# A change to a kernel

A Trainium2 kernel in Tile. Each change is traced through the code before it is run; then its result is given, and at the end why.

## The inputs

From the reference program:

~~~python
D_MODEL = 1024
BATCH = 1
SEQ = 1024
DEPTH = 1
CHUNK = 64
EPS = 1e-6
SSD_WIDTH = D_MODEL
SSD_HEAD_DIM = 64
SSD_HEADS = SSD_WIDTH // SSD_HEAD_DIM
SSD_GROUPS = 2
SSD_STATE = 128
SSD_CONV = 4
SSD_XBC = SSD_WIDTH + 2 * SSD_GROUPS * SSD_STATE
SC_WIDTH = D_MODEL
SC_GROUPS = 16
SC_CONV = 3
MIX_WIDTH = SSD_WIDTH + SC_WIDTH
IN_SIZES = (SSD_WIDTH, SSD_XBC, SSD_HEADS, SC_WIDTH, SC_WIDTH, SC_WIDTH)
IN_COLS = SSD_WIDTH + SSD_XBC + SSD_HEADS + 3 * SC_WIDTH
FFN_HIDDEN = 2816
FFN_CONV = 3
DT_MIN = 0.001
DT_MAX = 0.1
kernel_name = "hybrid_ssd_shortconv_adaln_block"
_first_inputs = setup_inputs
_narrow_inputs = setup_inputs
~~~

The reference program's inputs, by name, type and shape:

~~~text
x: float32 [1, 1024, 1024]
c: float32 [1, 1024]
w_ada: float32 [1, 1024, 6144]
b_ada: float32 [1, 6144]
norm1_w: float32 [1, 1024]
w_in: float32 [1, 1024, 5648]
ssd_conv_w: float32 [1, 4, 1536]
ssd_conv_b: float32 [1, 1536]
dt_bias: float32 [1, 16]
a_log: float32 [1, 16]
d_skip: float32 [1, 16]
ssd_norm_w: float32 [1, 1024]
sc_conv_w: float32 [1, 3, 1024]
sc_norm_w: float32 [1, 1024]
w_out: float32 [1, 2048, 1024]
norm2_w: float32 [1, 1024]
w_up: float32 [1, 1024, 5632]
ffn_conv_w: float32 [1, 3, 5632]
ffn_conv_b: float32 [1, 5632]
w_down: float32 [1, 2816, 1024]
final_norm_w: float32 [1024]
~~~

## The kernel

This version passes the check below. Parts that the changes do not touch are left out, as marked.

~~~python
from contextlib import ExitStack
import numpy as np
import concourse.bass as bass
import concourse.tile as tile
from concourse import mybir
from concourse._compat import with_exitstack
F32 = mybir.dt.float32
F32R = mybir.dt.float32r
I32 = mybir.dt.int32
AF = mybir.ActivationFunctionType
ALU = mybir.AluOpType
P = 128
T = 1024
D = 1024
ND = D // P
NT = T // P
NH = 16
HD = 64
NF = 22
EPS = 1e-6
CH = NT * NH
V_N1, V_CW, V_CB, V_SW, V_SN, V_YN, V_N2 = 0, 8, 56, 68, 92, 100, 108
V_FW, V_FB, V_C, V_BA = 116, 248, 292, 300
NV = 348
C_ID, C_CC, C_IN, C_SU, C_ON, C_SEL, C_SI = 0, 128, 256, 384, 512, 640, 672
NC = 688
@with_exitstack
def block_kernel(ctx: ExitStack, tc: tile.TileContext, x, crow, w_adat, w_m, w_z, w_dt,
                 w_out, w_up, w_down, vecs, rows, fnw, consts, out):
    nc = tc.nc
    PSUM = bass.MemoryType.PSUM
    left, right = "left", "right"
    pc = ctx.enter_context(tc.tile_pool(name="pc", bufs=1, side=left))
    ph = tc.alloc_tile_pool(name="ph", bufs=32, side=left)
    pw = tc.alloc_tile_pool(name="pw", bufs=4, side=left)
    pt = tc.alloc_tile_pool(name="pt", bufs=4, side=left)
    psm = ctx.enter_context(tc.tile_pool(name="psm", bufs=2, side=right))
    pd = ctx.enter_context(tc.tile_pool(name="pd", bufs=1, space=bass.MemoryType.DRAM))
    pg = ctx.enter_context(tc.tile_pool(name="pg", bufs=2, space=PSUM))
    ps = ctx.enter_context(tc.tile_pool(name="ps", bufs=4, space=PSUM))
    uid = [0]
    def nm(s):
        uid[0] += 1
        return f"{s}{uid[0]}"
    def big():
        return pg.tile([P, T], F32, tag="pg", name=nm("pg"))
    def bank():
        return ps.tile([P, 512], F32, tag="ps", name=nm("ps"))
    def hhalf(dt=F32R):
        return ph.tile([P, 512], dt, tag="H", name=nm("H"))
    def hpage():
        return hhalf(), hhalf()
    def small(dt=F32):
        return psm.tile([P, 512], dt, tag="sm", name=nm("sm"))
    def tpage(dt=F32):
        return pt.tile([P, T], dt, tag="T", name=nm("T"))
    def halves(page):
        return page[:, 0:512], page[:, 512:]
    def rawpage():
        return pw.tile([P, 1024], F32, tag="raw", bufs=3, name=nm("raw"))
    vec = pc.tile([P, NV], F32, name="vec")
    cst = pc.tile([P, NC], F32, name="cst")
    rw = pc.tile([P, 3, NH], F32, name="rw")
    ident = cst[:, C_ID:C_ID + P]
    ones = cst[:, C_ON:C_ON + P]
    def col(i):
        return vec[:, i:i + 1]
    def rsqrt(src, n, inv, space=None):
        def t_():
            return space.pop() if space else pc.tile([P, n], F32, tag=f"rs{n}", bufs=8,
                                                     name=nm("rs"))
# ... lines 72 to 86 left out
        return y
    def split(hi, lo, src, scale=None, eng=None):
        if scale is None:
            nc.scalar.activation(hi, src, AF.Copy)
            (eng or nc.vector).tensor_tensor(lo, src, hi.bitcast(F32), op=ALU.subtract)
        else:
            nc.scalar.activation(hi, src, AF.Copy, scale=scale)
            nc.vector.scalar_tensor_tensor(lo, src, scale, hi.bitcast(F32), op0=ALU.mult,
                                           op1=ALU.subtract)
    def mm3(o, ah, al, bh, bl, start, stop):
        nc.tensor.matmul(o, ah, bh, start=start, stop=False)
        nc.tensor.matmul(o, ah, bl, start=False, stop=False)
        nc.tensor.matmul(o, al, bh, start=False, stop=stop)
    def gemm_ct(w, hT, lT):
        o = big()
        wh = w[0].rearrange("p (k c) -> p k c", c=P)
        wl = w[1].rearrange("p (k c) -> p k c", c=P)
        for hf in range(2):
            s = slice(hf * 512, hf * 512 + 512)
            for k in range(ND):
                mm3(o[:, s], wh[:, k, :], wl[:, k, :], hT[k][hf], lT[k][hf],
                    k == 0, k == ND - 1)
        return o
    def load_w(src, fold=None, pool=None):
        raw = rawpage()
        nc.sync.dma_start(raw, src)
        if fold is not None:
            r2 = raw.rearrange("p (k c) -> p k c", c=512)
            nc.vector.tensor_tensor(r2, r2, fold.unsqueeze(1).to_broadcast([P, 2, 512]),
                                    op=ALU.mult)
        pool = pool or pw
        h = pool.tile([P, 1024], F32R, tag="wh", bufs=None if pool is pw else 2, name=nm("wh"))
        l = pool.tile([P, 1024], F32R, tag="wl", bufs=None if pool is pw else 2, name=nm("wl"))
        split(h, l, raw)
        return h, l
    def crow_in(t):
        nc.sync.dma_start(t, crow.partition_broadcast(P))
        nc.scalar.activation(t, t, AF.Silu)
        return t
    def mod_tile(name):
        return pc.tile([P, ND], F32, name=name)
    def mod_sum(t, sec, k, cr, raw=None):
        raw = rawpage() if raw is None else raw
        nc.sync.dma_start(raw, w_adat[sec * ND + k])
        nc.vector.scalar_tensor_tensor(raw, raw, 1.0, cr, op0=ALU.mult, op1=ALU.mult,
                                       accum_out=t[:, k:k + 1])
    def mod_shift(t, k, n, sec):
        b = V_BA + sec * ND + k
        nc.vector.tensor_tensor(t[:, k:k + n], t[:, k:k + n], vec[:, b:b + n], op=ALU.add)
    def mod_scale(t, k, n, sec, nv):
        mod_shift(t, k, n, sec)
        nc.vector.scalar_tensor_tensor(t[:, k:k + n], t[:, k:k + n], 1.0,
                                       vec[:, nv + k:nv + k + n], op0=ALU.add, op1=ALU.mult)
    def gate_out(t, sec):
        mod_shift(t, 0, ND, sec)
        o = bank()
        nc.tensor.transpose(o[:ND, 0:P], t, ident)
        gt = pc.tile([ND, P], F32, tag="gt", name=nm("gt"))
        nc.scalar.activation(gt, o[:ND, 0:P], AF.Copy)
        gd = pd.tile([D], F32, name=nm("gd"))
        nc.sync.dma_start(gd.rearrange("(k p) -> k p", p=P), gt)
        return gd
    px = tc.alloc_tile_pool(name="px", bufs=1, side=right)
    X = px.tile([P, NT, D], F32, name="X")
    a1 = tc.alloc_tile_pool(name="a1", bufs=1, side=left)
    ssq = pc.tile([P, NT], F32, name="ssq")
    A1c, sh1 = mod_tile("A1c"), mod_tile("sh1")
    b1p = mod_tile("b1p")
    def bcpage():
        return a1.tile([P, T], F32, tag="BC", bufs=4, name=nm("bc"))
    def mod1(k):
        mod_sum(A1c, 1, k, cr, bcpage())
        nc.vector.tensor_scalar(A1c[:, k:k + 1], A1c[:, k:k + 1], b1p[:, k:k + 1], col(V_N1 + k),
                                op0=ALU.add, op1=ALU.mult)
        mod_sum(sh1, 0, k, cr, bcpage())
        nc.gpsimd.tensor_tensor(sh1[:, k:k + 1], sh1[:, k:k + 1], col(V_BA + k), op=ALU.add)
    def xload(q):
        for c in range(q * 4, q * 4 + 4):
            nc.sync.dma_start(X[:, c, :], x[c * P:(c + 1) * P, :])
    def xnorm(q):
        for c in range(q * 4, q * 4 + 4):
            junk = a1.tile([P, D], F32, tag="seg", bufs=2, name=nm("junk"))
# ... lines 169 to 183 left out
    nc.sync.dma_start(vec, vecs)
    nc.gpsimd.tensor_scalar(b1p, vec[:, V_BA + ND:V_BA + 2 * ND], 1.0, None, op0=ALU.add)
    xnorm(0)
    mod1(0)
# ... lines 188 to 195 left out
    def gpart(j, k, q):
        s = slice(q * 512, q * 512 + 512)
        ks = slice(k * P, (k + 1) * P)
        mm3(g8[j][:, s], w8[j][0][:, ks], w8[j][1][:, ks], hT[k][q], lT[k][q],
            k == 0, k == ND - 1)
    for k in range(ND):
# ... lines 202 to 204 left out
        for q in range(2):
            s = slice(q * 512, q * 512 + 512)
            o = bank()
            for i in range(4):
                nc.tensor.transpose(o[:, i * P:(i + 1) * P],
# ... lines 210 to 214 left out
        if k == 0:
# ... lines 216 to 218 left out
            wdr = a1.tile([P, ND, NH], F32, tag="cb", bufs=2, name="wdr")
# ... lines 220 to 222 left out
    for k in range(ND):
        for q in range(2):
            gpart(1, k, q)
    odt = [bank(), bank()]
    for k in range(ND):
        for q in range(2):
# ... lines 229 to 233 left out
    px = tc.alloc_tile_pool(name="px2", bufs=4, side=right, reuse_waits="tile")
    def xquarter(dt=F32):
        return px.tile([P, 4, 512], dt, tag="xq", name=nm("xq"))
    xq = [[xquarter(), xquarter()] for g in range(2)]
    def xv(c, g):
        return xq[g][c // 4][:, c % 4, :]
    dts = a1.tile([2 * NH, T], F32, tag="seg", bufs=2, name="dts")
    for hf in range(2):
        nc.vector.tensor_copy(dts[:, hf * 512:hf * 512 + 512], odt[hf][:2 * NH, :])
    o = bank()
    for c in range(NT):
        nc.tensor.matmul(o[:, c * NH:(c + 1) * NH], dts[:, c * P:(c + 1) * P],
                         cst[:2 * NH, C_SI:C_SI + NH], start=True, stop=True)
    def sm(name):
        return pc.tile([P, CH], F32, name=name)
    def hb(a):
        return a.unsqueeze(1).to_broadcast([P, NT, NH])
    def v3(a):
        return a.rearrange("p (c h) -> p c h", h=NH)
    dt, ccv, Ein, Dec, Cd = sm("dt"), sm("ccv"), sm("Ein"), sm("Dec"), sm("Cd")
    aneg = pc.tile([P, NH], F32, name="aneg")
# ... lines 255 to 272 left out
    nc.vector.tensor_tensor(v3(ac), v3(dt), hb(aneg), op=ALU.mult)
    o = bank()
    for i, cc in enumerate((C_CC, C_IN, C_SU, C_ON)):
        nc.tensor.matmul(o[:, i * P:(i + 1) * P], cst[:, cc:cc + P], ac, start=True, stop=True)
    nc.vector.tensor_copy(ccv, o[:, 0:P])
    ncv = sm("ncv")
    nc.vector.tensor_scalar(ncv, o[:, 0:P], -1.0, None, op0=ALU.mult)
    for i, d in ((1, Ein), (2, Dec), (3, Cd)):
        nc.scalar.activation(d, o[:, i * P:(i + 1) * P], AF.Exp)
    o = bank()
    nc.tensor.transpose(o[:, 0:P], ccv, ident)
    nc.scalar.activation(ccT, o[:, 0:P], AF.Copy)
    ccd = pd.tile([CH * P], F32, name="ccd")
    nc.sync.dma_start(ccd.rearrange("(p t) -> p t", t=P), ccT)
    B = [None, None]
    Cm = [None, None]
    def to_time(t, j):
        for q in range(2):
            o = bank()
            for i in range(4):
                c = q * 4 + i
                nc.tensor.transpose(o[:, i * P:(i + 1) * P], t[:, c * P:(c + 1) * P], ident)
            nc.scalar.activation(xq[j // 4][q][:, :, j % 4 * P:(j % 4 + 1) * P],
                                 o.rearrange("p (c d) -> p c d", d=P), AF.Copy)
    late = []
    def flush():
        while late:
            late.pop(0)()
# ... lines 301 to 317 left out
    NQ = NF // 2
    tdn = [[pd.tile([P, T], F32, name=f"tdn{i}{q}") for q in range(2)] for i in range(NQ)]
    def sub(o, i0, i1, eng=None):
        (eng or nc.vector).tensor_tensor(o, i0, i1, op=ALU.subtract)
    def combine(i, src, dst, pages):
        pages0 = pages
        if i % 2 == 0 or pages:
            pages = pages or [a1.tile([P, T], F32, tag="seg", bufs=2, name=nm("cmb")) for q in range(2)]
            (a, c), (b, d) = [halves(t) for t in pages]
            io = [(t, slice(0, T), q) for q, t in enumerate(pages)]
        else:
            a, b, c = [a1.tile([P, 512], F32, tag="st", bufs=3, name=nm("cmb")) for q in range(3)]
            d = a1.tile([P, 512], F32, tag="xd", bufs=1, name=nm("cmb"))
            io = [(t, slice(h * 512, h * 512 + 512), q) for t, h, q in
                  ((a, 0, 0), (b, 0, 1), (d, 1, 1), (c, 1, 0))]
        for t, s, q in io:
            nc.sync.dma_start(t, src[q][:, s])
        eng = nc.gpsimd if pages0 else None
        sub(a, b, a, eng)
        sub(b, d, b)
        sub(d, d, a, eng)
        sub(c, c, d)
        for t, s, q in io:
            nc.sync.dma_start(dst[q][:, s], t)
    tout = [[pd.tile([P, T], F32, name=f"tout{i}{q}") for q in range(2)] for i in range(8)]
    cmb = list(range(NQ + 8))
    tmv = [[pd.tile([P, T], F32, name=f"tmv{k}{q}") for q in range(2)] for k in range(4)]
    def whole(o, k, q):
        nc.vector.tensor_tensor(o, hT[k][q].bitcast(F32), lT[k][q].bitcast(F32), op=ALU.add)
    def combine_h(k):
        a, b = halves(tpage())
        c, d = small(), small()
        whole(a, k, 1)
# ... lines 351 to 359 left out
    def combine_w(i, pages=None):
        w, t = (w_out, tout[i]) if i < 8 else (w_down, tdn[i - 8])
        m = i if i < 8 else i - 8
        combine(i, [w[0, m], w[1, m]], t, pages)
    g1, g2 = mod_tile("g1"), mod_tile("g2")
    NCMB = (1, 1, 2, 1, 2, 1, 2, 1, 2, 1)
    for n, j in enumerate((10, 11, 0, 1, 2, 3, 4, 5, 6, 7)):
        g = gemm_ct(load_w(w_m[j]), hT, lT)
        flush()
        xbc(j, g)
        for i in [cmb.pop(0) for _ in range(NCMB[n])]:
            combine_w(i)
        if n in (1, 3, 5, 7):
            combine_h(n // 2)
    state = [None, None]
    def ssd(c, g):
        cs = slice(c * P, (c + 1) * P)
        xg = xv(c, g)
        i0 = c * NH + g * 8
        seg = a1.tile([P, 8, P], F32, tag="seg", bufs=2, name=nm("seg"))
        nc.sync.dma_start(seg.rearrange("p h t -> p (h t)"),
                          ccd[i0 * P:(i0 + 8) * P].partition_broadcast(P))
        nc.vector.tensor_tensor(seg, seg, ccv[:, i0:i0 + 8].unsqueeze(2).to_broadcast([P, 8, P]),
                                op=ALU.min)
        for h in range(8):
            nc.scalar.activation(seg[:, h, :], seg[:, h, :], AF.Exp,
                                 bias=ncv[:, i0 + h:i0 + h + 1])
        o = bank()
        nc.tensor.matmul(o[:, 0:P], B[g][:, cs], Cm[g][:, cs], start=True, stop=True)
        nc.tensor.transpose(o[:, P:2 * P], B[g][:, cs], ident)
        cb = a1.tile([P, P], F32, tag="cb", bufs=2, name=nm("cb"))
        nc.vector.tensor_tensor(cb, o[:, 0:P], cst[:, C_IN:C_IN + P], op=ALU.mult)
        bt = a1.tile([P, P], F32, tag="bt", bufs=2, name=nm("bt"))
        nc.scalar.activation(bt, o[:, P:2 * P], AF.Copy)
        nc.vector.tensor_tensor(seg, seg, cb.unsqueeze(1).to_broadcast([P, 8, P]),
                                op=ALU.mult)
        def hv(a):
            return a.rearrange("p (h d) -> p h d", d=HD)
        def hc(a):
            return a[:, i0:i0 + 8].unsqueeze(2).to_broadcast([P, 8, HD])
        xd = a1.tile([P, 512], F32, tag="xd", bufs=1, name=nm("xd"))
        nc.vector.tensor_tensor(hv(xd), hv(xg), hc(dt), op=ALU.mult)
        y = bank()
        for h in range(8):
            nc.tensor.matmul(y[:, h * HD:(h + 1) * HD], seg[:, h, :],
                             xd[:, h * HD:(h + 1) * HD], start=True, stop=True)
        nc.gpsimd.tensor_tensor(hv(xg), hv(xg),
                                rw[:, 2, g * 8:g * 8 + 8].unsqueeze(2).to_broadcast(
                                    [P, 8, HD]), op=ALU.mult)
        nc.vector.tensor_tensor(xg, y, xg, op=ALU.add)
        if c > 0:
            yo = bank()
            nc.tensor.matmul(yo, Cm[g][:, cs], state[g], start=True, stop=True)
            tp = small()
            nc.vector.tensor_tensor(hv(tp), hv(yo), hc(Ein), op=ALU.mult)
            nc.vector.tensor_tensor(xg, xg, tp, op=ALU.add)
        if c < NT - 1:
            dx = small()
            nc.gpsimd.tensor_tensor(hv(dx), hv(xd), hc(Dec), op=ALU.mult)
            so = bank()
            nc.tensor.matmul(so, bt, dx, start=True, stop=True)
            ns = a1.tile([P, 512], F32, tag="st", bufs=3, name=nm("st"))
            if c == 0:
                nc.scalar.activation(ns, so, AF.Copy)
            else:
                nc.gpsimd.tensor_tensor(hv(ns), hv(state[g]), hc(Cd), op=ALU.mult)
                nc.vector.tensor_tensor(ns, so, ns, op=ALU.add)
            state[g] = ns
    flush()
    npage = [0]
    cur = [None]
    pv = [None]
    wts = {}
    def w_half():
        if cur[0] is None:
            n = npage[0]
            npage[0] += 1
            pool, nb = (pv[0], 1) if pv[0] and n % 5 == 4 else (pw, None)
            h, l = [pool.tile([P, 1024], F32R, tag=t, bufs=nb, name=nm(t)) for t in ("wh", "wl")]
            cur[0] = (h[:, 512:], l[:, 512:])
            return h[:, 0:512], l[:, 0:512]
        r, cur[0] = cur[0], None
        return r
    def prep(p, srcs, s3_tile, two, sums, early=None):
        rg, rv = rawpage(), rawpage()
        W = wts[p] = {}
        nc.sync.dma_start(rg, srcs[0])
        nc.sync.dma_start(rv, srcs[1])
        a11, a12 = halves(rg)
        a21, a22 = halves(rv)
        s3 = []
        def sp(name, src, eng=early):
            def f():
                W[name] = w_half()
                split(W[name][0], W[name][1], src if src is not None else s3[0], eng=eng)
            return f
        def sub3():
            s3.append(s3_tile())
            sums.tensor_tensor(s3[0], a11, a21, op=ALU.subtract)
        def tt(o, i0, i1, op):
            return lambda: sums.tensor_tensor(o, i0, i1, op=op)
        first = [sp("A11", a11, None)] + ([sp("A12", a12, None)] if two else [])
        rest = [sub3, tt(a21, a21, a22, ALU.add), tt(a11, a21, a11, ALU.subtract),
                sp("S2", a11), sp("S1", a21), sp("S3", None)]
        if not two:
            rest.append(sp("A12", a12))
        rest += [sp("A22", a22), tt(a12, a12, a11, ALU.subtract), sp("S4", a12)]
        if p == ("s", 0):
            rest[5:] = rest[7:] + rest[5:7]
        return first + rest
    spairs = []
    for j in range(0, 8, 2):
        spairs += [(20 + j, 28 + j), (21 + j, 29 + j), (12 + j, 13 + j)]
    NS = len(spairs)
    def prep_s(p):
        return prep(("s", p), [w_m[i] for i in spairs[p]],
                    lambda: psc[0].tile([P, 512], F32, tag="t3", bufs=1, name=nm("s3")), p < 2,
                    nc.gpsimd if p > 3 else nc.vector)
    psc = [None]
    grow = pc.tile([P, D], F32, name="grow")
    yss = pc.tile([P, 2 * NT], F32, name="yss")
    A2c, sh2 = mod_tile("A2c"), mod_tile("sh2")
    ysd = [pd.tile([P, T], F32, name=f"ysd{j}") for j in range(8)]
    OPS = {n: [None] * 4 for n in ("B11", "B21", "T1", "T2", "T3", "T4", "B22")}
    def load_grow(gd):
        nc.sync.dma_start(grow, gd.partition_broadcast(P))
    def ssd_norm(g):
        r = rsqrt(yss[:, g * NT:(g + 1) * NT], NT, 1.0 / 512)
        for c in range(NT):
            nc.vector.tensor_scalar(xv(c, g), xv(c, g), r[:, c:c + 1], None, op0=ALU.mult)
    def ssd_tile(j, t):
        g, js = j // 4, slice(j % 4 * P, (j % 4 + 1) * P)
        for q in range(2):
            o = bank()
            for i in range(4):
                nc.tensor.transpose(o[:, i * P:(i + 1) * P], xv(q * 4 + i, g)[:, js], ident)
            nc.scalar.activation(t[:, q * 512:q * 512 + 512], o, AF.Copy, scale=col(V_YN + j))
        nc.sync.dma_start(ysd[j], t)
    def pair_ops(k, raw, h, l):
        nc.sync.dma_start(raw, tmv[k][0])
        split(h, l, raw)
        for i, n in enumerate(("T2", "T1")):
            OPS[n][k] = h[:, i * 512:i * 512 + 512], l[:, i * 512:i * 512 + 512]
    def quarter_pages():
        t = xquarter(F32R).rearrange("p a b -> p (a b)")
        return t[:, 0:T], t[:, T:]
    for g in range(2):
        wz = [load_w(w_z[g, i]) for i in range(4)]
        for tg in range(4):
            for i in range(2):
                ssd(tg * 2 + i, g)
            os_ = halves(big())
            for k in range(ND):
                wh = wz[k // 2][0][:, (k % 2) * 512:(k % 2) * 512 + 512]
                wl = wz[k // 2][1][:, (k % 2) * 512:(k % 2) * 512 + 512]
# ... lines 515 to 525 left out
            if g == 1:
                if tg == 0:
                    ssd_norm(0)
                if tg in (1, 2):
                    for j in (2 * tg - 2, 2 * tg - 1):
                        ssd_tile(j, rawpage())
            if cmb and tg < 3:
                combine_w(cmb.pop(0), [rawpage(), rawpage()])
            if g == 0 and tg < 2:
                pair_ops(3 * tg, rawpage(), tpage(F32R), tpage(F32R))
            if g == 1 and tg == 2:
                pair_ops(1, rawpage(), *quarter_pages())
                pair_ops(2, rawpage(), *quarter_pages())
                w0 = prep_s(0)
    a1.release()
    psc[0] = tc.alloc_tile_pool(name="psc", bufs=1, side=left, reuse_waits="tile")
    def sc_page(tag, bufs):
        return psc[0].tile([P, T], F32, tag=tag, bufs=bufs, name=nm(tag))
    def add(o, i0, i1):
        nc.vector.tensor_tensor(o, i0, i1, op=ALU.add)
    def prod(o, wname, bname, p, start, stop, ks=range(4)):
        w, b_ = wts[p][wname], OPS[bname]
        for k in ks:
            s = slice(k * P, (k + 1) * P)
            mm3(o, w[0][:, s], w[1][:, s], b_[k][0], b_[k][1], start and k == 0,
                stop and k == 3)
    def prod_to(wname, bname, p):
        o = bank()
        prod(o, wname, bname, p, True, True)
        return o
    nxt = []
    def take(n):
        for _ in range(min(n, len(nxt))):
            nxt.pop(0)()
    for k in range(4):
        OPS["B11"][k] = hT[k][0], lT[k][0]
        OPS["B21"][k] = hT[k + 4][0], lT[k + 4][0]
        OPS["B22"][k] = hT[k + 4][1], lT[k + 4][1]
    std = pd.tile([16, T], F32, name="std")
    rd = pd.tile([16, T], F32, name="rd")
    sel = pc.tile([P, 32], F32R, name="sel")
    nc.vector.tensor_copy(sel, cst[:, C_SEL:C_SEL + 32])
    yd = [pd.tile([P, T], F32, name=f"yd{j}") for j in range(8)]
    def stats(j, q, tile):
        s = slice(q * 512, q * 512 + 512)
        t = []
        def squares():
            sq = psc[0].tile([P, 512], F32, tag="sq", bufs=3, name=nm("sq"))
            nc.scalar.activation(sq, acs[j][:, s], AF.Square)
            t.extend([sq, tile(F32R), tile(F32R)])
            split(t[1], t[2], sq)
        def sums():
            o = bank()
            nc.tensor.matmul(o[:32, :], sel, t[1], start=True, stop=False)
            nc.tensor.matmul(o[:32, :], sel, t[2], start=False, stop=True)
            d = t[0] if tile is small else tile(F32)
            nc.scalar.activation(d[:2, :], o[:2, :], AF.Copy)
            nc.scalar.dma_start(std[2 * j:2 * j + 2, s], d[:2, :])
        return squares, sums
    stq = []
    def stat():
        if stq and stq[0][0] is None:
            stq.pop(0)[1]()
        if stq:
            f = stq[0]
            f[0]()
            stq[0] = (None, f[1])
    def sc_stats(j0, j1, pg_):
        n = (j1 - j0) * 16
        st, *space = [pg_[:n, i * P:(i + 1) * P] for i in range(4)]
        nc.sync.dma_start(st, std[2 * j0:2 * j1].rearrange("g (c t) -> (g c) t", t=P))
        r = rsqrt(st, P, 1.0 / 64, space)
        nc.sync.dma_start(rd[2 * j0:2 * j1].rearrange("g (c t) -> (g c) t", t=P), r)
    def uts(tag):
        return psc[0].tile([P, 512], F32, tag=tag, bufs=1, name=nm(tag))
    acs = {}
    def pair_s(p, g, v):
# ... lines 603 to 612 left out
        for i, f in enumerate((g, v)):
            j = p // 3 * 2 + i
            nc.vector.tensor_tensor(acs[j], f, acs[j], op=ALU.mult)
            nc.sync.dma_start(yd[j], acs[j])
            stq.extend([stats(j, q, small if p < NS - 1 else hhalf) for q in range(2)])
    for tag, n, w in (("ac", 3, T), ("v", 1, T), ("u", 1, 512), ("t3", 1, 512), ("u2", 1, 512),
                      ("u3", 1, 512)):
        psc[0].tile([P, w], F32, tag=tag, bufs=n, name=nm("r"))
    k0, k1 = ("s", 0), ("s", 1)
    with tc.high_priority(offset=100):
        for f in w0:
            f()
        p1 = prod_to("A11", "B11", k0)
        u = uts("u")
        nc.scalar.activation(u, p1, AF.Copy)
        p2 = prod_to("A12", "B21", k0)
        gs = big()
        add(gs[:, 0:512], p2, u)
        p6 = prod_to("S2", "T2", k0)
        u2, u3 = uts("u2"), uts("u3")
# ... lines 633 to 637 left out
        raw = sc_page("ac", 3)
# ... lines 639 to 651 left out
    add(gs[:, 512:], p3, u3)
    nxt = prep_s(1)
    take(2)
    p1 = prod_to("A11", "B11", k1)
    u = uts("u")
    nc.scalar.activation(u, p1, AF.Copy)
    p2 = prod_to("A12", "B21", k1)
    gs1 = big()
    add(gs1[:, 0:512], p2, u)
    for j, t in enumerate(tpages):
        ssd_tile(4 + j, t)
    take(4)
    for k, raw in ((0, traw[2]), (1, traw[3])):
# ... lines 665 to 679 left out
    def mod_half(t, sec, k):
        if k == 0:
            hs[0] = pc.tile([P, 2, ND], F32, tag="hs", bufs=2, name=nm("hs"))
        for q in range(2):
            s, w = slice(q * 512, q * 512 + 512), small()
            nc.sync.dma_start(w, w_adat[sec * ND + k][:, s])
            nc.vector.scalar_tensor_tensor(w, w, 1.0, cr[:, s], op0=ALU.mult, op1=ALU.mult,
                                           accum_out=hs[0][:, q, k:k + 1])
        if k == ND - 1:
            add(t, hs[0][:, 0, :], hs[0][:, 1, :])
    for p in range(1, NS):
        k0 = ("s", p)
        nxt = prep_s(p + 1) if p + 1 < NS else []
        g_, v_ = gs, v
        gs = big() if p > 1 else gs1
        if p > 1:
            p1 = prod_to("A11", "B11", k0)
        pair_s(p - 1, g_, v_)
        if p > 1:
# ... lines 699 to 718 left out
        if p > 1:
            p2 = prod_to("A12", "B21", k0)
            add(gs[:, 0:512], p2, u)
        stat()
        take(2)
# ... lines 724 to 736 left out
        if p == NS - 2:
            sc_stats(0, 6, rawpage())
    pair_s(NS - 1, gs, v)
    mod_scale(A2c, 0, ND, 4, V_N2)
    mod_shift(sh2, 0, ND, 3)
    Y = [None] * 16
    pys = [None]
    def yhalf(dt=F32):
        return pys[0].tile([P, 512], dt, tag="ys", name=nm("ys"))
    for j in range(8):
        Y[j] = [hhalf(F32), hhalf(F32)]
    def ssd_load(q):
        for j in range(8):
            nc.sync.dma_start(Y[j][q], ysd[j][:, q * 512:q * 512 + 512])
    ssd_load(0)
    for f in stq:
        f[0]()
    psc[0].release()
    pys[0] = tc.alloc_tile_pool(name="pys", bufs=16, side=left, reuse_waits="tile")
    for j in range(8):
        Y[8 + j] = [yhalf(), yhalf()]
    def sc_pair(i, q):
        rt, s = halves(tpage()), slice(q * 512, q * 512 + 512)
        for h in range(2):
            j = 2 * i + h
            y = Y[8 + j][q]
            nc.sync.dma_start(y, yd[j][:, s])
            for g in range(2):
                nc.sync.dma_start(rt[h][g * 64:(g + 1) * 64, :],
                                  rd[2 * j + g, s].partition_broadcast(64))
            nc.vector.scalar_tensor_tensor(y, y, col(V_SN + j), rt[h], op0=ALU.mult, op1=ALU.mult)
    def sw_operands(Y, load, eng=None):
        def m1(i):
            return Y(i)[0], load(i, 0, 0), []
        def m2(i):
            gl, gr, vl, vr = Y(i)
            return vl, load(i, 0, 1), [lambda: sub(gl, gl, gr, eng), lambda: add(gr, gr, vr)]
        def m5(i):
            gl, gr, vl, vr = Y(i)
            return gr, load(i, 2, 0), [lambda: sub(gr, vr, gl)]
        def m6(i):
            gl, gr, vl, vr = Y(i)
            return gr, load(i, 3, 1), [lambda: sub(vl, vl, gr, eng)]
        def m3(i):
            return Y(i)[2], load(i, 1, 1), []
        def m7(i):
            return Y(i)[0], load(i, 3, 0), []
        def m4(i):
            return Y(i)[3], load(i, 2, 1), []
        return m1, m2, m5, m6, m3, m7, m4
    def acc_banks():
        return list(halves(big())) + [bank(), bank()]
    def operand(f, i, ring, eng=None):
        h, l = ring()
        a, w, after = f(i)
        split(h[:, 0:512], l[:, 0:512], a)
        split(h[:, 512:], l[:, 512:], w, eng=eng)
        for g in after:
            g()
        return h[:, 0:512], l[:, 0:512], h[:, 512:], l[:, 512:]
    def dmm(o, c, op, start, stop):
        ah, al, bh, bl = op
        cs = slice(c * P, (c + 1) * P)
        mm3(o, ah[:, cs], al[:, cs], bh, bl, start, stop)
    later = []
    def defer(n):
        for _ in range(min(n, len(later))):
            later.pop(0)()
    def product(f, n, ring, o=None, i0=0, i1=None, pops=1, eng=None):
        o = o or acc_banks()
        for i in range(i0, n if i1 is None else i1):
            op = operand(f, i, ring, eng)
            for c in range(4):
                dmm(o[c], c, op, i == 0, i == n - 1)
            defer(pops)
        return o
    nring = [0]
    wq = [None]
    def ring_o():
        n = nring[0]
        nring[0] += 1
        if n % 3 == 0:
            return tpage(F32R), tpage(F32R)
        return [pw.tile([P, T], F32R, tag=t, name=nm(t)) for t in ("wh", "wl")]
    NM2 = 3
    quarters = [(i, 0, 0) for i in range(7)] + [(i, 0, 1) for i in range(NM2)] + [(7, 0, 0)]
    quarters += [(i, 0, 1) for i in range(NM2, 8)]
    for page, half in ((2, 0), (3, 1), (1, 1), (3, 0), (2, 1)):
        quarters += [(i, page, half) for i in range(8)]
    ahead = []
    def fetch():
        if not quarters:
            return
        i, page, half = quarters.pop(0)
        if wq[0] is None:
            t, wq[0] = halves(rawpage())
        else:
            t, wq[0] = wq[0], None
        src = w_out[page, i] if page < 2 else tout[i][page - 2]
        nc.sync.dma_start(t, src[:, half * 512:half * 512 + 512])
        ahead.append(t)
    def load_o(i, page, half):
        fetch()
        return ahead.pop(0)
    def Yo(i):
        return Y[2 * i] + Y[2 * i + 1]
    m1, m2, m5, m6, m3, m7, m4 = sw_operands(Yo, load_o)
    def gate(t, c, hf):
        s = slice(hf * 512, hf * 512 + 512)
        nc.vector.tensor_tensor(t, t, grow[:, s], op=ALU.mult)
        add(xa[c][:, s], xa[c][:, s], t)
    def hset():
        return [hhalf(F32) for c in range(4)]
    for j, f in enumerate(stq):
        later += [f[1]] + [lambda j=j: sc_pair(j, 0)] * (j < 3)
    for _ in range(4):
        fetch()
    later += [lambda: ssd_load(1), lambda: sc_stats(6, 8, pgs)]
    pgs = hhalf(F32)
    o = product(m1, 8, ring_o, i1=7, pops=2, eng=nc.gpsimd)
    later += [lambda: sc_pair(3, 0)] + [lambda i=i: sc_pair(i, 1) for i in range(4)]
    o2 = product(m2, 8, ring_o, i1=NM2, eng=nc.gpsimd)
    op = operand(m1, 7, ring_o)
    for c in range(4):
        dmm(o[c], c, op, False, True)
    px.release()
    pxa = tc.alloc_tile_pool(name="pxa", bufs=1, side=right, reuse_waits="tile")
    xa = [pxa.tile([P, D], F32, name=f"xa{c}") for c in range(NT)]
    later += [lambda c=c: nc.sync.dma_start(xa[c], x[c * P:(c + 1) * P, :]) for c in range(NT)]
    acc = hset()
    for c in range(4):
        nc.scalar.activation(acc[c], o[c], AF.Copy)
    o = product(m2, 8, ring_o, o2, NM2, eng=nc.gpsimd)
    c11 = hset()
    for c in range(4):
        add(c11[c], o[c], acc[c])
    later += [lambda: None] * 2 + [lambda c=c: gate(c11[c], c, 0) for c in range(4)]
    o = product(m5, 8, ring_o)
    u4 = hset()
    for c in range(4):
        nc.scalar.activation(u4[c], o[c], AF.Copy)
    o = product(m6, 8, ring_o)
    for c in range(4):
        add(acc[c], o[c], acc[c])
        add(u4[c], u4[c], acc[c])
    o = product(m3, 8, ring_o)
    c12 = hset()
    for c in range(4):
        add(c12[c], o[c], u4[c])
    x2d = [pd.tile([P, D], F32, name=f"x2d{c}") for c in range(NT)]
    def x_norm(c):
        nc.sync.dma_start(x2d[c], xa[c])
        sq = pc.tile([P, 2], F32, tag="sq1", bufs=4, name=nm("sq1"))
        junk = small()
        for hf in range(2):
            nc.scalar.activation(junk, xa[c][:, hf * 512:hf * 512 + 512], AF.Square,
                                 accum_out=sq[:, hf:hf + 1])
        nc.vector.tensor_tensor(sq[:, 0:1], sq[:, 0:1], sq[:, 1:2], op=ALU.add)
        r = rsqrt(sq[:, 0:1], 1, 1.0 / D)
        xn[c] = xa[0] if c == NT - 1 else xa[c]
        if c < NT - 1:
            nc.scalar.activation(xn[c], xa[c], AF.Copy, scale=r)
        else:
            nc.scalar.activation(xn[c][:, 0:512], xa[c][:, 0:512], AF.Copy, scale=r)
            nc.vector.tensor_scalar(xn[c][:, 512:], xa[c][:, 512:], r, None, op0=ALU.mult)
    def f_tile(q, k):
        o = bank()
        for i in range(4):
            nc.tensor.transpose(o[:, i * P:(i + 1) * P], xn[4 * q + i][:, k * P:(k + 1) * P], ident)
        f = yhalf()
        nc.scalar.activation(f, o, AF.Identity, scale=A2c[:, k:k + 1], bias=sh2[:, k:k + 1])
        return f
    xn = [None] * NT
    f0, f1 = [None] * ND, [None] * ND
    def half0(k):
        f0[k] = f_tile(0, k)
        o = OPS["B11" if k < 4 else "B21"]
        o[k % 4] = hpage()
        split(o[k % 4][0], o[k % 4][1], f0[k])
    for c in range(4):
        later += [lambda c=c: gate(c12[c], c, 1), lambda c=c: x_norm(c)]
    o = product(m7, 8, ring_o)
    for c in range(4):
        add(acc[c], o[c], acc[c])
        add(u4[c], o[c], u4[c])
    later += [lambda k=k: half0(k) for k in range(8)]
    for c in range(4):
        later += [lambda c=c: gate(u4[c], c + 4, 1), lambda c=c: gate(acc[c], c + 4, 0)]
    NL = 4
    o4 = product(m4, 8, ring_o, i1=8 - NL, pops=3)
    ops = [operand(m4, i, ring_o) for i in range(8 - NL, 8)]
    defer(len(later))
    npage[0] = 0
    def prep_u(p):
        def s3_tile():
            if p == 0:
                return s3_first
            return pv[0].tile([P, 512], F32, tag="t3", bufs=1, name=nm("s3"))
        return prep(p, [w_up[2 * p], w_up[2 * p + 1]], s3_tile, p < 2,
                    nc.gpsimd if p > 1 else nc.vector, nc.gpsimd if p == 0 else None)
    w0 = prep_u(0)
    u_first, s3_first = halves(rawpage())
    for f in w0[:5]:
        f()
    w0 = w0[5:]
    for c in range(4):
        for i in range(NL):
            dmm(o4[c], c, ops[i], False, i == NL - 1)
        t = hhalf(F32)
        nc.vector.tensor_tensor(t, o4[c], grow[:, 0:512], op=ALU.mult)
        add(xa[c + 4][:, 0:512], xa[c + 4][:, 0:512], t)
        with tc.high_priority(offset=60):
            x_norm(c + 4)
    load_grow(gd2)
    nput = [0]
    def f1_tiles(k):
        f1[k] = f_tile(1, k)
        f1[k + 4] = f_tile(1, k + 4)
    def put(name, k, src, eng=None):
        n = nput[0]
        nput[0] += 1
        if n < 8:
            d = hpage()
        elif n < 12:
            d = halves(tpage(F32R))
        elif n == 15:
            d = small(F32R), small(F32R)
        else:
            d = yhalf(F32R), yhalf(F32R)
        OPS[name][k] = d
        split(d[0], d[1], src, eng=eng)
    for f in w0:
        f()
    p6, p5 = halves(big())
    G = {0: big()}
    p7 = G[0][:, 0:512]
    p1 = bank()
    prod(p1, "A11", "B11", 0, True, True)
    nc.scalar.activation(u_first, p1, AF.Copy)
    f1_tiles(0)
    f1_tiles(1)
    p2 = bank()
    prod(p2, "A12", "B21", 0, True, True)
    f1_tiles(2)
    f1_tiles(3)
    pxa.release()
    for k in range(4):
        t3 = small()
        with tc.high_priority(offset=60):
            sub(f0[k], f1[k], f0[k])
            sub(t3, f1[k + 4], f1[k])
            sub(f1[k], f1[k + 4], f0[k])
            put("T2", k, f1[k])
            put("T1", k, f0[k])
            put("T3", k, t3)
        prod(p6, "S2", "T2", 0, True, True, [k])
        prod(p5, "S1", "T1", 0, True, True, [k])
        prod(p7, "S3", "T3", 0, True, True, [k])
    for k in range(4):
        sub(f0[k + 4], f0[k + 4], f1[k], nc.gpsimd)
        put("T4", k, f0[k + 4], nc.gpsimd)
        put("B22", k, f1[k + 4], nc.gpsimd)
    pv[0] = tc.alloc_tile_pool(name="pv", bufs=1, side=right, reuse_waits="tile")
    hd = [pd.tile([P, T], F32, name=f"hd{p}") for p in range(NF - 1)]
    def utile(tag):
        return pv[0].tile([P, 512], F32, tag=tag, bufs=1, name=nm(tag))
    cv = {}
    def conv_in(g, j):
        t = pv[0].tile([P, T], F32, tag="cv", bufs=3, name=nm("cv"))
        nc.scalar.activation(t, g, AF.Identity, scale=col(V_FW + 88 + j), bias=col(V_FB + j))
        return t
    def conv_taps(t, g, j):
        for i in (1, 2):
            nc.vector.scalar_tensor_tensor(t[:, i:], g[:, :T - i], col(V_FW + (2 - i) * 44 + j),
                                           t[:, i:], op0=ALU.mult, op1=ALU.add)
    def gate_end(p):
        g = G[p]
        cv[p, 0] = conv_in(g, p)
        take(2)
        conv_taps(cv[p, 0], g, p)
        nc.scalar.activation(cv[p, 0], cv[p, 0], AF.Silu)
    def pair_end(p):
        last = p == NF - 1
        o = hp_tile(p) if last else cv[p, 1]
        nc.vector.tensor_tensor(o, cv[p, 0], cv[p, 1], op=ALU.mult)
        if not last:
            nc.sync.dma_start(hd[p], o)
    def prod1(p):
        p1 = bank()
        prod(p1, "A11", "B11", p, True, True)
        return p1
    def copy1(p1):
        u = utile("u")
        nc.scalar.activation(u, p1, AF.Copy)
        return u
    def prod2(p):
        p2 = bank()
        prod(p2, "A12", "B21", p, True, True)
        return p2
    early_ops = []
    def early_operand(i):
        def load():
            raw = rawpage()
            nc.sync.dma_start(raw[:, 0:512], hd[2 * i][:, 0:512])
            nc.sync.dma_start(raw[:, 512:], w_down[0, i, :, 0:512])
            early_ops.append([raw])
        def sp(j):
            def f():
                h, l = w_half()
                split(h, l, early_ops[i][0][:, j * 512:j * 512 + 512])
                early_ops[i] += [h, l]
            return f
        load()
        return [sp(0), sp(1)]
    u = u_first
    for p in range(NF):
        nxt = prep_u(p + 1) if p + 1 < NF else sum(map(early_operand, range(3)), [])
        if p:
            G[p] = big()
            if p > 1:
                p1 = prod1(p)
            gate_end(p - 1)
            if p > 1:
                u = copy1(p1)
            p6 = bank()
            prod(p6, "S2", "T2", p, True, True)
        u2, u3 = utile("u2"), utile("u3")
        add(u2, p6, u)
        take(3)
        if p:
            pair_end(p - 1)
            take(1)
            p5, p7 = bank(), bank()
            prod(p5, "S1", "T1", p, True, True)
            prod(p7, "S3", "T3", p, True, True)
        v = pv[0].tile([P, T], F32, tag="v", bufs=1, name=nm("v"))
        add(u3, p7, u2)
        add(v[:, 512:], p5, u3)
        add(u2, p5, u2)
        take(2)
        if p > 1:
            p2 = prod2(p)
        add(G[p][:, 0:512], p2, u)
        if p == 0:
            u, p2 = copy1(prod1(1)), prod2(1)
        p4 = bank()
        prod(p4, "A22", "T4", p, True, True)
        add(v[:, 0:512], p4, u3)
        cv[p, 1] = conv_in(v, NF + p)
        take(2)
        conv_taps(cv[p, 1], v, NF + p)
        p3 = bank()
        prod(p3, "S4", "B22", p, True, True)
        add(G[p][:, 512:], p3, u2)
        take(20)
    NE = len(early_ops)
    o = acc_banks()
    for i in range(NE):
        for c in range(4):
            dmm(o[c], c, early_ops[i][1:], i == 0, False)
    pys[0].release()
    pt.release()
    pw.release()
    ph.release()
    pl = ctx.enter_context(tc.tile_pool(name="pl", bufs=1, side=left, reuse_waits="tile"))
    def load_d(i, page, half):
        if first:
            return first.pop()
        t = pl.tile([P, 512], F32, tag="wr", bufs=6, name=nm("wr"))
        src = w_down[page, i] if page < 2 else tdn[i][page - 2]
        nc.sync.dma_start(t, src[:, half * 512:half * 512 + 512])
        return t
    def ring():
        return [pl.tile([P, T], F32R, tag="ring", bufs=12, name=nm("rg")) for i in range(2)]
    hp = {}
    def hp_tile(k):
        hp[k] = pl.tile([P, T], F32, name=f"hp{k}")
        return hp[k]
    def load_hid(k):
        if k < NF - 1:
            nc.sync.dma_start(hp_tile(k), hd[k])
    def L(k):
        return hp[k][:, 0:512]
    def R(k):
        return hp[k][:, 512:]
    first = []
    first.append(load_d(NE, 0, 0))
    acc = [pl.tile([P, 512], F32, name=f"acc{c}") for c in range(4)]
    def Yd(i):
        for k in (2 * i, 2 * i + 1):
            if k not in hp:
                load_hid(k)
        return L(2 * i), R(2 * i), L(2 * i + 1), R(2 * i + 1)
    m1, m2, m5, m6, m3, m7, m4 = sw_operands(Yd, load_d)
    def m1(i):
        load_hid(2 * i)
        return L(2 * i), load_d(i, 0, 0), []
    def gate_t4(i):
        def f():
            t = R(2 * i)
            nc.sync.dma_start(t, tdn[i][0][:, 512:])
            nc.vector.tensor_tensor(t, t, grow[:, 0:512], op=ALU.mult)
        return f
    def m4(i):
        return R(2 * i + 1), R(2 * i), []
    later += [lambda: None] * 4 + [lambda: gate_end(NF - 1), lambda: pair_end(NF - 1)]
    o = product(m1, NQ, ring, o, NE)
    for c in range(4):
        nc.scalar.activation(acc[c], o[c], AF.Copy)
    pv[0].release()
    pr_ = ctx.enter_context(tc.tile_pool(name="pr", bufs=1, side=right, reuse_waits="tile"))
    o = product(m2, NQ, ring)
    def xtile(c, hf):
        t = pr_.tile([P, 512], F32, tag="xt", bufs=2, name=nm("xt"))
        nc.sync.dma_start(t, x2d[c][:, hf * 512:hf * 512 + 512])
        return t
    sq = pc.tile([P, 2, NT], F32, name="sqf")
    def gated(t, c, hf):
        xt = xtile(c, hf)
        nc.vector.tensor_tensor(t, t, grow[:, hf * 512:hf * 512 + 512], op=ALU.mult)
        nc.vector.tensor_tensor(t, t, xt, op=ALU.add)
    def squared(t, c, hf, junk=None):
        junk = small() if junk is None else junk
        nc.scalar.activation(junk, t, AF.Square, accum_out=sq[:, hf, c:c + 1])
        nc.vector.tensor_tensor(t, t, fw[:, hf * 512:hf * 512 + 512], op=ALU.mult)
    res = {}
    def finish(n0, n1):
        n = n1 - n0
        r = pc.tile([P, n], F32, tag=f"rf{n}", bufs=2, name=nm("rf"))
# ... lines 1166 to 1178 left out
    fw = pr_.tile([P, D], F32, name="fw")
    nc.sync.dma_start(fw, fnw.partition_broadcast(P))
    for c in range(4):
        res[c, 0] = pr_.tile([P, 512], F32, name=f"y{c}")
        add(res[c, 0], o[c], acc[c])
    def rest(c):
        def f():
            xt, t = xtile(c + 4, 0), acc[c]
            nc.vector.tensor_tensor(t, t, grow[:, 0:512], op=ALU.mult)
            add(t, t, xt)
        return f
    def done(c, hf):
        def f():
            gated(res[c, hf], c, hf)
            squared(res[c, hf], c, hf)
        return f
    def fin(n0, n1):
        return lambda: finish(n0, n1)
    later += [lambda: None] * 3 + [done(c, 0) for c in range(4)]
    o = product(m5, NQ, ring)
    u4 = [pr_.tile([P, 512], F32, name=f"u4{c}") for c in range(4)]
    for c in range(4):
        nc.scalar.activation(u4[c], o[c], AF.Copy)
    o = product(m6, NQ, ring)
    for c in range(4):
        add(acc[c], o[c], acc[c])
        add(u4[c], u4[c], acc[c])
    later += [gate_t4(i) for i in range(NQ)]
    o = product(m3, NQ, ring)
    for c in range(4):
        t = res[c, 1] = pr_.tile([P, 512], F32, name=f"z{c}")
        add(t, o[c], u4[c])
    later += [done(0, 1), done(1, 1), fin(0, 2), done(2, 1), done(3, 1), fin(2, 4)]
    o = product(m7, NQ, ring)
    for c in range(4):
        add(acc[c], o[c], acc[c])
# ... lines 1215 to 1217 left out
    NL = 5
    o = product(m4, NQ, ring, i1=NQ - NL)
    ops = [operand(m4, i, ring) for i in range(NQ - NL, NQ)]
    defer(len(later))
# ... lines 1222 to 1245 left out
def _cols(a):
    return np.ascontiguousarray(a.reshape(-1, P).T)
def _stationary(w):
    k, n = w.shape
    return np.ascontiguousarray(
        w.reshape(k // P, P, n // P, P).transpose(2, 1, 0, 3).reshape(n // P, P, k))
def _moving(w):
    k, n = w.shape
    return np.ascontiguousarray(
        w.reshape(k // 256, 2, P, 2, 512).transpose(3, 0, 2, 1, 4).reshape(2, k // 256, P, 1024))
def kernel(**inputs):
# ... lines 1257 to 1262 left out
    NFH = w_up.shape[1] // 2
    up = _stationary(w_up)
    arrays = {
# ... lines 1266 to 1271 left out
        "w_out": _moving(a["w_out"][0]),
        "w_up": np.stack([up[:NF], up[NF:]], axis=1).reshape(2 * NF, P, 1024),
        "w_down": _moving(a["w_down"][0]),
        "vecs": np.concatenate(
# ... lines 1276 to 1284 left out
    args = {
        k: nc.dram_tensor("in_" + k, v.shape, mybir.dt.from_np(v.dtype), kind="ExternalInput").ap()
        for k, v in arrays.items()
    }
    out = nc.dram_tensor("out_0", (T, D), F32, kind="ExternalOutput").ap()
# ... lines 1290 to 1294 left out
~~~

## The check

Each version is built for the chip and then run in the instruction-level simulator with its race detector on. The run must end, and the outputs must be finite and agree with the reference within bounds. A version can fail by a data race, a semaphore race, a deadlock, NaN or inf, wrong values, a read of memory that it has not written, or a refusal by the build. The simulator fills memory that was never written with NaN and refuses most reads of bytes that still belong to an earlier tile. Tile gives a tile its slot at its first write; tiles of one tag take their slots in the order in which the code first writes them, while other ready work may be reordered; a deadlock over slots is found when the kernel is built.

## Change 1, to the kernel above

~~~diff
--- before.py
+++ after.py
@@ -434,7 +434,7 @@
         if cur[0] is None:
             n = npage[0]
             npage[0] += 1
-            pool, nb = (pv[0], 1) if pv[0] and n % 5 == 4 else (pw, None)
+            pool, nb = (pv[0], 1) if pv[0] and n % 5 == 0 else (pw, None)
             h, l = [pool.tile([P, 1024], F32R, tag=t, bufs=nb, name=nm(t)) for t in ("wh", "wl")]
             cur[0] = (h[:, 512:], l[:, 512:])
             return h[:, 0:512], l[:, 0:512]
@@ -815,7 +815,7 @@
     def ring_o():
         n = nring[0]
         nring[0] += 1
-        if n % 3 == 0:
+        if n == 0 or n > 15 and n % 3 == 0:
             return tpage(F32R), tpage(F32R)
         return [pw.tile([P, T], F32R, tag=t, name=nm(t)) for t in ("wh", "wl")]
     NM2 = 3
@@ -871,7 +871,7 @@
     for c in range(4):
         add(c11[c], o[c], acc[c])
     later += [lambda: None] * 2 + [lambda c=c: gate(c11[c], c, 0) for c in range(4)]
-    o = product(m5, 8, ring_o)
+    o = product(m5, 8, ring_o, eng=nc.gpsimd)
     u4 = hset()
     for c in range(4):
         nc.scalar.activation(u4[c], o[c], AF.Copy)
@@ -935,7 +935,7 @@
         return prep(p, [w_up[2 * p], w_up[2 * p + 1]], s3_tile, p < 2,
                     nc.gpsimd if p > 1 else nc.vector, nc.gpsimd if p == 0 else None)
     w0 = prep_u(0)
-    u_first, s3_first = halves(rawpage())
+    u_first, s3_first = [hhalf(F32) for i in range(2)]
     for f in w0[:5]:
         f()
     w0 = w0[5:]
@@ -967,6 +967,9 @@
         split(d[0], d[1], src, eng=eng)
     for f in w0:
         f()
+    w1 = prep_u(1)
+    for f in w1[:2]:
+        f()
     p6, p5 = halves(big())
     G = {0: big()}
     p7 = G[0][:, 0:512]
@@ -977,6 +980,10 @@
     f1_tiles(1)
     p2 = bank()
     prod(p2, "A12", "B21", 0, True, True)
+    p1n = bank()
+    prod(p1n, "A11", "B11", 1, True, True)
+    p2n = bank()
+    prod(p2n, "A12", "B21", 1, True, True)
     f1_tiles(2)
     f1_tiles(3)
     pxa.release()
@@ -1050,7 +1057,7 @@
         return [sp(0), sp(1)]
     u = u_first
     for p in range(NF):
-        nxt = prep_u(p + 1) if p + 1 < NF else sum(map(early_operand, range(3)), [])
+        nxt = w1[2:] if p == 0 else prep_u(p + 1) if p + 1 < NF else sum(map(early_operand, range(3)), [])
         if p:
             G[p] = big()
             if p > 1:
@@ -1078,7 +1085,7 @@
             p2 = prod2(p)
         add(G[p][:, 0:512], p2, u)
         if p == 0:
-            u, p2 = copy1(prod1(1)), prod2(1)
+            u, p2 = copy1(p1n), p2n
         p4 = bank()
         prod(p4, "A22", "T4", p, True, True)
         add(v[:, 0:512], p4, u3)
~~~

### Trace

1. Hunks, in order.
- `w_half`: the page placed in `pv` becomes n%5==0 instead of 4; tags "wh"/"wl" (`pw` 4 slots, `pv` 1).
- `ring_o`: operands n=1..15 all use `pw` "wh"/"wl"; tag "T" only for n=0 and n=18, 21, ...
- m5 product: the low split of the weight half moves to GpSimd.
- `u_first`, `s3_first`: leave tag "raw" (3 slots) for tag "H" (32 slots).
- `prep_u(1)` is traced early; its A11 and A12 splits are traced before the first products.
- New banks `p1n`, `p2n` of tag "ps" (4 slots).
- `nxt` for p=0 is `w1[2:]`; `copy1` and `p2` use `p1n`, `p2n`.

2. `ring_o`. Numbering: m1 i=0..6 is n=0..6, m2 i=0..2 is 7..9, m1 i=7 is 10, m2 i=3..7 is 11..15, m5 is 16..23, m4 is 48..55. Can four "wh" slots carry n=1..15? Each operand is read by its `dmm` calls right after `operand`, so n=5 waits on n=1 and n=15 on n=11, always earlier code. Operand 10 needs `sc_pair(3, 0)`, popped in the first m2 trip. The held `ops` are n=52..55: 54 in "T", three in `pw`, leaving one slot for weight page 0. No cycle.

3. m5 on GpSimd. `split(h[:, 512:], l[:, 512:], w, eng=eng)`: `w` is half of a raw page and `h`, `l` are ring pages, all SBUF. The Trainium skill, "PSUM — Partial Sum Buffer", bars GpSimd from PSUM, and no operand lies there. The F32R output on this engine is the form already built for m1 and m2 by the same `split` line. The arithmetic is unchanged.

4. Weight pages before the loop. The s phase uses 12×7 = 84 halves, so `cur[0]` is None at `npage[0] = 0`. Page 0 = A11₀, A12₀; 1 = S2₀, S1₀; 2 = S3₀, A22₀; 3 = S4₀, A11₁; 4 = A12₁, later S2₁. `pv[0]` is still None, so page 4 is a fifth `pw` page. Is a slot freed without it? Page 0 is released after `prod(p2, "A12", "B21", 0, ...)`. That product needs `half0` operands and a bank after those of `f1_tiles(0)` and `(1)`, which drain into "ys". None reads page 4, so the split waits and the products go ahead of it.

5. Tag "raw". `prep_u(0)` holds two slots; `rg` of `prep_u(1)` takes the third, vacated by hunk 4; `rv` waits for the A22₀ or S4₀ split, both earlier code. `s3_tile` for p=1 is called from `sub3` in `w1[2:]`, after `pv[0]` exists.

6. Pages in the loop. p=0: `take(3)` = sub3, tt, tt; `take(2)` = S2₁, S1₁ (page 5, now `pv`); `take(2)` = S3₁, A22₁ (page 6, with 1 and 2 released by p5, p7, p4). p=1: pages 7, 8, 9 join 6 in `pw` (page 4 freed by p6), page 10 in `pv` is written at `take(20)` after p5 and p7 freed page 5. Middle, p=2: it reads 7, 8, 9, 10; page 11 is S2₃, S1₃, written after p1 and p6 freed page 7. Last, p=21: halves 147..153 lie in pages 73, 74, 75 (`pv`), 76; early operands take 77, 78, 79, all `pw`. Page 79 waits for page 74, freed by p5, which needs only S1, T1 and a bank. Final residents 76..79 make four.

7. Banks. First writes: p1, four `f_tile` banks, p2, p1n, p2n, four more `f_tile` banks. p2, p1n, p2n stay until `add(G[p][:, 0:512], p2, u)` and `copy1(p1n)`. One slot remains; each `f_tile` bank is freed by its own activation into `yhalf` (8 f0 + 8 f1 = 16 slots). For p=0, p6 and p5 are halves of a `big()` and p7 is in `G[0]`, so no further bank is required before p2 is read. In p=1: p2n, p6, then p5, p7 make at most four. Values: `p1n`, `p2n` are the same products as `prod1(1)`, `prod2(1)`, and `wts[1]` has A11 and A12 from `w1[:2]` before they are traced.

8. Tag "H", counted at the `put` calls. `Y`, `acc`, `u4`, `c11`, `c12` are finished after `defer(len(later))`; `s3_first` ends at the S3₀ split; each `t` ends at its `add`. Resident: 16 halves from `half0`, live for the whole loop, and now `u_first`. `put` n=0..7 adds 16 halves: T2₀, T1₀, T3₀, T2₁, T1₁, T3₁, T2₂, T1₂. The total is 33 against `bufs=32`; the constant `n < 8` fitted exactly 32 before. The 33rd tile is the low half of T1₂, and it must wait for `u_first`.

9. Does the release of `u_first` depend on that tile? Its readers are `add(u2, p6, u)` and `add(G[p][:, 0:512], p2, u)`.
- p6 needs T2₀..₂ (slots 32 and below) and T2₃ (n=9, tag "T").
- The second add overwrites p7, so it follows `add(u3, p7, u2)`; p7 needs T3₂ (n=8) and T3₃ (n=11), both "T". n=8..11 fill the four "T" slots, freed by operand 54.
- `t3 = small()` for k=3 waits only on earlier T3 splits; the subs for k=3 touch `f0[3]`, `f1[3]`, `f1[7]`.
- `u2`, `u3` are in `pv`, which reuses the space of `xa`, last read by `f1_tiles(3)`.
Only p5 reads T1₂. p5 is columns 512.. of the tile whose columns 0..511 are p6: 512 fp32 is one bank, so the two occupy different banks and share no bytes. The adds that read p5 sit between the two readers in code but write `v` and `u2`, which the last reader does not touch. The data graph therefore has no cycle: p6 k=3, p7 k=2..3 and three VectorE adds can be placed ahead of the blocked split, after which T1₂ low gets the slot and p5 finishes.

10. First reads. `u_first` is written whole by `nc.scalar.activation(u_first, p1, AF.Copy)` before either add; `s3_first` by `sub3` before its split. Both are [128, 512] F32, as the raw halves were. No semaphore is written by hand; no block with waits is removed. `rsqrt` and `pair_s` are partly left out and are not changed by these hunks.

11. Weighing. No race, wrong value, unwritten read or illegal operand appears, and no pool grows. Three places now rely on later ready work moving ahead of a waiting first write: page 4, page 79, and the 33rd "H" tile. The last is the riskiest; a slot deadlock at build would follow if anything tied p6, p7 or the `G[0]` add to p5. It closes on `add(G[p][:, 0:512], p2, u)`, whose inputs and target never involve T1₂. The forecast is a pass, with deadlock as the main alternative.

Verdict before the run: it passes the check (chance of passing: 62 in 100).

### Result

The version deadlocked.

~~~text
DeadlockException: Deadlock detected!
Tile H1271_7028 (needed by I-7030, InstTensorTensor from kernel.py::91) is waiting for a slot of tag 'H' of pool 'ph' (bufs=32); all of that tag's slots are held by H1142_6494, H1143_6495, H1146_6505, H1147_6506, H1150_6516, H1151_6517, H1156_6546, H1157_6547, H1160_6557, H1161_6558, H1164_6568, H1165_6569, H1171_6599, H1172_6600, H1175_6610, H1176_6611, H1189_6677, H1254_6973, H1255_6974, H1256_6977, H1257_6978, H1258_6981, H1259_6982, H1261_6998, H1262_6999, H1263_7002, H1264_7003, H1265_7006, H1266_7007, H1268_7023, H1269_7024, H1270_7027.
Tile pg1307_7190 (needed by I-7264, InstTensorTensor from kernel.py::545) is waiting for a slot of tag 'pg' of pool 'pg' (bufs=2); all of that tag's slots are held by pg1231_6857, pg1232_6858.
Tile ps1312_7202 (needed by I-7203, InstMatmult from kernel.py::97) is waiting for a slot of tag 'ps' of pool 'ps' (bufs=4); all of that tag's slots are held by ps1242_6901, ps1244_6927, ps1300_7145, ps1304_7169.
Tile raw1328_7305 (needed by I-7307, InstDMACopy from kernel.py::447) is waiting for a slot of tag 'raw' of pool 'pw' (bufs=3); all of that tag's slots are held by raw1305_7186, raw1306_7187, raw1327_7304.
Tile wh1315_7224 (needed by I-7258, InstActivation from kernel.py::90) is waiting for a slot of tag 'wh' of pool 'pw' (bufs=4); all of that tag's slots are held by wh1221_6830, wh1229_6853, wh1302_7163, wh1309_7193.
Tile wh1325_7300 (needed by I-7324, InstActivation from kernel.py::90) is waiting for a slot of tag 'wh' of pool 'pv' (bufs=1); all of that tag's slots are held by wh1297_7138.
If the tiles on a line above must be live at the same time, raise bufs= for their tag or give some of them another tag.
  line 1297, in kernel: with _tile.TileContext(nc) as tc:
~~~

## Trying a fix

Step 8 counts the fault: H1271_7028 is the low half of T1₂, tile 33 for `bufs=32`; H1189_6677 is `u_first`. Step 9's escape failed: ps1242_6901, `p2`, is still held, so `add(G[p][:, 0:512], p2, u)` never ran. `u_first` must leave "H"; the short-lived `s3_first` can stay.

~~~diff
--- before.py
+++ after.py
@@ -936,5 +936,5 @@
                     nc.gpsimd if p > 1 else nc.vector, nc.gpsimd if p == 0 else None)
     w0 = prep_u(0)
-    u_first, s3_first = [hhalf(F32) for i in range(2)]
+    u_first, s3_first = rawpage()[:, 0:512], hhalf(F32)
     for f in w0[:5]:
         f()
~~~

The 16 halves from `half0` and the 16 from `put` now fill "H" exactly. The new user of "raw" is first written after both loads of `prep_u(1)`, so it waits for a page of `prep_u(0)`, freed by splits that need neither `p1` nor `u_first`. The early products stay. The remaining risk is a second slot wait that the first hid, at page 79 or among the four banks; a pass is likely. Chance of passing: 84 in 100.

The patched version passed the check.

The run confirms that moving `u_first` alone out of "H" ends the deadlock; it was not run on a chip. The patch cures the fault for the check and keeps `s3_first` in "H" and the early products. It gives up half of the move out of "raw": a page there, half of it unused, is held until `u_first` is last read.

## Why change 1 failed

The rule comes from the check and the message: a first write waits until a holder of its tag is released. The 31 operand halves among the holders live through the whole loop, so only `u_first` could free a slot, and its last reader was not scheduled. The message does not name the edge that blocked that reader. What held it back is not shown; before it stands the sum `add(u2, p6, u)`, which reads p6. The last reader overwrites p7, so it follows `add(u3, p7, u2)`, which needs that sum. The other five waits fit a stall that starts there.

Before the change `u_first` lay in tag "raw", so "H" held exactly its 32 tiles and the split of T1 for k=2 waited for no slot that only later code frees.

On a chip. The build stops while the instructions are being ordered, so no program exists and nothing reaches a chip.

The trace in hindsight. Step 8 counted correctly and named the waiting tile. Step 9 dismissed this: "p6 k=3, p7 k=2..3 and three VectorE adds can be placed ahead of the blocked split". The p7 part of that was right: by the counter, page 2 (wh1223), which p7 reads as S3₀, is no longer among the holders of "wh" in `pw`. The last of the adds was not placed; whether p6 k=3 was, the message does not show.

The step took "may be reordered" as a guarantee. The printed code gave the warning: both readers of `u_first` stand after `put("T1", k, f0[k])`, one reads p6 from the tile that p5 is still accumulating into, and two adds that read p5 precede the last reader. A slot freed only by later code entangled with the waiter's consumer should have ranked as deadlock.

The forecast of step 11 rested on that assumption. Its other worries were not the cause: page 4 (wh1229_6853) received its slot, and the page 79 lines stand in the patched version.

To carry over. When a change moves a tile into another tag, count the tiles of that tag that are live at the peak against its `bufs`. If the missing slot is freed only by readers written after the waiting write, look for anything that could make those readers wait for it, such as a tile shared with a consumer of the waiting tile. Unless that is ruled out, do not count on a rescue by reordering.
